# GLA score folding into one summed operand, and a reworked final residual and output send in the two-layer hybrid block

A Trainium2 kernel in raw Bass, reviewed for correctness before it was run.

## The reference

~~~python
import math
import jax, jax.numpy as jnp
from jax import lax
import numpy as np
D_MODEL = 1024
BATCH = 1
SEQ = 512
DEPTH = 2
CTX_LEN = 256
GRID_W = 64
MIX_WIDTH = D_MODEL
GLA_HEADS = 4
GLA_DV = MIX_WIDTH // 2 // GLA_HEADS
GLA_DK = GLA_DV // 2
GLA_RANK = 16
GLA_TAU = 16.0
GLA_CHUNK = 64
GLA_K_W = GLA_HEADS * GLA_DK
GLA_V_W = GLA_HEADS * GLA_DV
FOURIER_GROUPS = 4
FOURIER_WIDTH = MIX_WIDTH // 4
CONV_GROUPS = 4
CONV_WIDTH = MIX_WIDTH - GLA_V_W - FOURIER_WIDTH
CONV_K = 3
FFN_HIDDEN = -(-8 * D_MODEL // (3 * 256)) * 256
RMS_EPS = 1e-6
N_MOD = 6
STATE_COLS = GLA_K_W + GLA_V_W + 2 * GLA_RANK
IN_COLS = STATE_COLS + GLA_K_W + GLA_V_W + FOURIER_WIDTH + 3 * CONV_WIDTH
STATE_SPLITS = [GLA_K_W, GLA_K_W + GLA_V_W, GLA_K_W + GLA_V_W + GLA_RANK]
MAIN_SPLITS = [
    STATE_COLS,
    STATE_COLS + GLA_K_W,
    STATE_COLS + GLA_K_W + GLA_V_W,
    STATE_COLS + GLA_K_W + GLA_V_W + FOURIER_WIDTH,
    STATE_COLS + GLA_K_W + GLA_V_W + FOURIER_WIDTH + CONV_WIDTH,
    STATE_COLS + GLA_K_W + GLA_V_W + FOURIER_WIDTH + 2 * CONV_WIDTH,
]
kernel_name = "hybrid_gla_fourier_conv_dit_block"
def rmsnorm(x, g):
    xf = x.astype(jnp.float32)
    y = xf * lax.rsqrt(jnp.mean(xf * xf, axis=-1, keepdims=True) + RMS_EPS)
    return (y * g.astype(jnp.float32)).astype(x.dtype)
def modulate(h, shift, scale):
    return h * (1 + scale) + shift
def flip(t):
    return jnp.flip(t, axis=1)
def grid_pos_embed(n_tokens, dim, dtype):
    rows = n_tokens // GRID_W
    row = jnp.repeat(jnp.arange(rows, dtype=jnp.float32), GRID_W)
    col = jnp.tile(jnp.arange(GRID_W, dtype=jnp.float32), rows)
    quarter = dim // 4
    freqs = 1.0 / (10000.0 ** (jnp.arange(quarter, dtype=jnp.float32) / quarter))
    def enc(p):
        ang = p[:, None] * freqs[None, :]
        return jnp.concatenate([jnp.sin(ang), jnp.cos(ang)], axis=-1)
    return jnp.concatenate([enc(row), enc(col)], axis=-1).astype(dtype)
def gla_chunked(q, k, v, logg, s0, with_output=True):
    f32 = jnp.float32
    b, l, h, dk = k.shape
    dv = v.shape[-1]
    n = l // GLA_CHUNK
    k = k.astype(f32).reshape(b, n, GLA_CHUNK, h, dk)
    v = v.astype(f32).reshape(b, n, GLA_CHUNK, h, dv)
    g = jnp.cumsum(logg.astype(f32).reshape(b, n, GLA_CHUNK, h, dk), axis=2)
    g_last = g[:, :, -1]
    k_upd = k * jnp.exp(g_last[:, :, None] - g)
    ds = jnp.einsum('bnjhd,bnjhv->nbhdv', k_upd, v)
    decay = jnp.moveaxis(jnp.exp(g_last), 1, 0)
    def step(s, inp):
        dec, d = inp
        return dec[..., None] * s + d, s
    s_final, s_start = lax.scan(step, s0.astype(f32), (decay, ds))
    if not with_output:
        return None, s_final
    q = q.astype(f32).reshape(b, n, GLA_CHUNK, h, dk)
    g_mid = g[:, :, GLA_CHUNK // 2 - 1][:, :, None]
    scores = jnp.einsum('bnihd,bnjhd->bnhij', q * jnp.exp(g - g_mid), k * jnp.exp(g_mid - g))
    mask = jnp.tril(jnp.ones((GLA_CHUNK, GLA_CHUNK), dtype=bool))
    scores = jnp.where(mask, scores, 0.0)
    o_intra = jnp.einsum('bnhij,bnjhv->bnihv', scores, v)
    o_inter = jnp.einsum('bnihd,nbhdv->bnihv', q * jnp.exp(g), s_start)
    return (o_intra + o_inter).reshape(b, l, h, dv), s_final
def gla_state_inputs(p_state, w_dec_f, b_dec_f, w_dec_b, b_dec_b):
    k, v, lr_f, lr_b = jnp.split(p_state, STATE_SPLITS, axis=-1)
    b, l = k.shape[:2]
    k = k.reshape(b, l, GLA_HEADS, GLA_DK)
    v = v.reshape(b, l, GLA_HEADS, GLA_DV)
    logg_f = jax.nn.log_sigmoid((lr_f @ w_dec_f + b_dec_f).astype(jnp.float32)) / GLA_TAU
    logg_b = jax.nn.log_sigmoid((lr_b @ w_dec_b + b_dec_b).astype(jnp.float32)) / GLA_TAU
    return (k, v, logg_f.reshape(b, l, GLA_HEADS, GLA_DK), logg_b.reshape(b, l, GLA_HEADS, GLA_DK))
def zero_state(b):
    return jnp.zeros((b, GLA_HEADS, GLA_DK, GLA_DV), jnp.float32)
def fourier_mix(u):
    b, l, w = u.shape
    uf = u.astype(jnp.float32).reshape(b, l, FOURIER_GROUPS, w // FOURIER_GROUPS)
    y = jnp.fft.fft2(uf, axes=(1, 3), norm="ortho").real
    return y.reshape(b, l, w).astype(u.dtype)
def short_conv(b_gate, c_gate, u, conv_w, conv_b):
    z = c_gate * u
    zp = jnp.pad(z, ((0, 0), (1, 1), (0, 0)))
    y = conv_w[0] * zp[:, :-2] + conv_w[1] * zp[:, 1:-1] + conv_w[2] * zp[:, 2:] + conv_b
    return b_gate * y
def context_states(h, w_in, w_dec_f, b_dec_f, w_dec_b, b_dec_b):
    p_state = h @ w_in[:, :STATE_COLS]
    k, v, gf, gb = gla_state_inputs(p_state, w_dec_f, b_dec_f, w_dec_b, b_dec_b)
    s0 = zero_state(h.shape[0])
    _, s_f = gla_chunked(None, k, v, gf, s0, with_output=False)
    _, s_b = gla_chunked(None, flip(k), flip(v), flip(gb), s0, with_output=False)
    return s_f, s_b
def token_mixer(h, w_in, w_dec_f, b_dec_f, w_dec_b, b_dec_b, gla_norm_w, conv_w, conv_b, w_out, s_f0, s_b0):
    b, l, _ = h.shape
    p = h @ w_in
    p_state, q, r, u_four, b_gate, c_gate, u_conv = jnp.split(p, MAIN_SPLITS, axis=-1)
    k, v, gf, gb = gla_state_inputs(p_state, w_dec_f, b_dec_f, w_dec_b, b_dec_b)
    q = q.reshape(b, l, GLA_HEADS, GLA_DK) * (GLA_DK ** -0.5)
    o_f, s_f = gla_chunked(q, k, v, gf, s_f0)
    o_b, s_b = gla_chunked(flip(q), flip(k), flip(v), flip(gb), s_b0)
    o = o_f + flip(o_b)
    o = o * lax.rsqrt(jnp.mean(o * o, axis=-1, keepdims=True) + RMS_EPS)
    o = o * gla_norm_w.astype(jnp.float32).reshape(GLA_HEADS, GLA_DV)
    y_gla = o.reshape(b, l, GLA_V_W).astype(h.dtype) * jax.nn.silu(r)
    y_four = fourier_mix(u_four)
    y_conv = short_conv(b_gate, c_gate, u_conv, conv_w, conv_b)
    y = jnp.concatenate([y_gla, y_four, y_conv], axis=-1) @ w_out
    return y, s_f, s_b
def ffn_sublayer(x, shift, scale, gate, g_pre, g_post, w_ffn_in, w_ffn_out):
    h = modulate(rmsnorm(x, g_pre), shift, scale)
    a, u = jnp.split(h @ w_ffn_in, 2, axis=-1)
    y = (jax.nn.silu(a) * u) @ w_ffn_out
    return x + gate * rmsnorm(y, g_post)
def setup_inputs(seed: int = 0) -> dict:
    key = jax.random.key(seed)
    ks = jax.random.split(key, 24)
    f32 = jnp.float32
    D = D_MODEL
    def nrm(k, shape, scale):
        return jax.random.normal(k, shape, f32) * scale
    def gain(k, shape):
        return 1.0 + 0.05 * jax.random.normal(k, shape, f32)
    return {
        "x": nrm(ks[0], (BATCH, SEQ, D), 1.0),
        "c": nrm(ks[1], (BATCH, D), 1.0),
        "ctx": nrm(ks[2], (BATCH, CTX_LEN, D), 1.0),
        "c_ctx": nrm(ks[3], (D,), 1.0),
        "w_mod": nrm(ks[4], (DEPTH, D, N_MOD * D), 0.5 * D ** -0.5),
        "b_mod": nrm(ks[5], (DEPTH, N_MOD * D), 0.02),
        "g_mix_pre": gain(ks[6], (DEPTH, D)),
        "g_mix_post": gain(ks[7], (DEPTH, D)),
        "g_ffn_pre": gain(ks[8], (DEPTH, D)),
        "g_ffn_post": gain(ks[9], (DEPTH, D)),
        "w_in": nrm(ks[10], (DEPTH, D, IN_COLS), D ** -0.5),
        "w_dec_f": nrm(ks[11], (DEPTH, GLA_RANK, GLA_K_W), GLA_RANK ** -0.5),
        "b_dec_f": nrm(ks[12], (DEPTH, GLA_K_W), 0.1),
        "w_dec_b": nrm(ks[13], (DEPTH, GLA_RANK, GLA_K_W), GLA_RANK ** -0.5),
        "b_dec_b": nrm(ks[14], (DEPTH, GLA_K_W), 0.1),
        "gla_norm_w": gain(ks[15], (DEPTH, GLA_V_W)),
        "conv_w": nrm(ks[16], (DEPTH, CONV_K, CONV_WIDTH), CONV_K ** -0.5),
        "conv_b": nrm(ks[17], (DEPTH, CONV_WIDTH), 0.02),
        "w_out": nrm(ks[18], (DEPTH, MIX_WIDTH, D), MIX_WIDTH ** -0.5),
        "w_ffn_in": nrm(ks[19], (DEPTH, D, 2 * FFN_HIDDEN), D ** -0.5),
        "w_ffn_out": nrm(ks[20], (DEPTH, FFN_HIDDEN, D), FFN_HIDDEN ** -0.5),
    }
def reference(x, c, ctx, c_ctx, w_mod, b_mod, g_mix_pre, g_mix_post, g_ffn_pre, g_ffn_post,
              w_in, w_dec_f, b_dec_f, w_dec_b, b_dec_b, gla_norm_w, conv_w, conv_b, w_out,
              w_ffn_in, w_ffn_out):
    n_lat = x.shape[1]
    x = x + grid_pos_embed(n_lat, x.shape[-1], x.dtype)[None]
    xc = ctx
    for i in range(DEPTH):
        last = i == DEPTH - 1
        mod_lat = jnp.split((jax.nn.silu(c) @ w_mod[i] + b_mod[i])[:, None, :], N_MOD, axis=-1)
        mod_ctx = jnp.split((jax.nn.silu(c_ctx) @ w_mod[i] + b_mod[i])[None, None, :], N_MOD, axis=-1)
        mix_w = (w_in[i], w_dec_f[i], b_dec_f[i], w_dec_b[i], b_dec_b[i], gla_norm_w[i], conv_w[i], conv_b[i], w_out[i])
        h_lat = modulate(rmsnorm(x, g_mix_pre[i]), mod_lat[0], mod_lat[1])
        h_ctx = modulate(rmsnorm(xc, g_mix_pre[i]), mod_ctx[0], mod_ctx[1])
        if last:
            s_f, s_b = context_states(h_ctx, w_in[i], w_dec_f[i], b_dec_f[i], w_dec_b[i], b_dec_b[i])
        else:
            s0 = zero_state(xc.shape[0])
            y_ctx, s_f, s_b = token_mixer(h_ctx, *mix_w, s0, s0)
            xc = xc + mod_ctx[2] * rmsnorm(y_ctx, g_mix_post[i])
            xc = ffn_sublayer(xc, mod_ctx[3], mod_ctx[4], mod_ctx[5], g_ffn_pre[i], g_ffn_post[i], w_ffn_in[i], w_ffn_out[i])
        y_lat, _, _ = token_mixer(h_lat, *mix_w, s_f, s_b)
        x = x + mod_lat[2] * rmsnorm(y_lat, g_mix_post[i])
        x = ffn_sublayer(x, mod_lat[3], mod_lat[4], mod_lat[5], g_ffn_pre[i], g_ffn_post[i], w_ffn_in[i], w_ffn_out[i])
    return x
_drawn_inputs = setup_inputs
def setup_inputs(seed=0):
    import zlib
    import numpy as np
    out = dict(_drawn_inputs(seed))
    spreads = {}
    factors = {'ctx': 2.79,
     'c_ctx': 4.06,
     'g_mix_post': 3.214,
     'g_ffn_post': 3.18,
     'b_dec_f': 4.914,
     'b_dec_b': 4.862,
     'gla_norm_w': 5.357,
     'conv_b': 8.0}
    for name, (base, spread) in spreads.items():
        noise = np.random.default_rng([zlib.crc32(name.encode()), seed]).standard_normal(out[name].shape)
        drawn = base * np.exp(spread * noise) if base else spread * noise
        out[name] = __import__('jax').numpy.asarray(drawn.astype(out[name].dtype))
    for name, factor in factors.items():
        out[name] = (out[name] * factor).astype(out[name].dtype)
    return out
~~~

## The kernel before

This version passed the check below.

Parts that the change does not touch are left out, as marked.

~~~python
import itertools
from contextlib import ExitStack
import numpy as np
import concourse.bass as bass
from concourse import mybir
from concourse.alu_op_type import AluOpType as ALU
F32 = mybir.dt.float32
F32R = mybir.dt.float32r
I32 = mybir.dt.int32
ACT = mybir.ActivationFunctionType
P = 128
DEPTH, D, SEQ, CTX = 2, 1024, 512, 256
TOK = SEQ + CTX
KT = D // P
TT_ALL, TT_LAT = TOK // P, SEQ // P
HEADS, DK, DV, RANK, CHUNK = 4, 64, 128, 16, 64
HID = 2816 // P
BLOCKS = (8, 8, 6)
EPS = 1e-6
LN_SET = "natural_log_exp_and_others"
KW, VW, FW = HEADS * DK, HEADS * DV, 256
C_LR = KW + VW
C_Q = C_LR + 2 * RANK
C_R = C_Q + KW
C_F = C_R + VW
C_B, C_C, C_U = C_F + FW, C_F + 2 * FW, C_F + 3 * FW
W_IN = ([("lr", 0, C_LR)] + [("k", j, j * P) for j in range(2)] + [("v", j, KW + j * P) for j in range(4)]
# ... lines 28 to 30 left out
STATE_NAMES = ("lr", "k", "v")
STEPS = [(0, 4), (1, 5), (0, 5), (1, 4), (0, 0), (1, 3), (0, 1), (1, 2), (0, 2), (1, 1), (0, 3), (1, 0)]
GROUPS, MW = 3, 2048
MOD_UNIT = {(0, 0): "G0", (0, 1): "N0", (0, 2): "N0", (1, 0): "G0", (1, 1): "G0", (1, 2): "G0"}
X_PIECES = 2
PB, PG, PCW, PCB, PGN, PCOLS = 0, 48, 80, 86, 88, 92
FAST = 4
HALF = TOK // 2
LOW_P, LOW_S = (0, 1, 2, 5, 6), (3, 4)
WHOLE = {0: (1, 1), 1: (1, 2), 6: (2, 2)}
READ_ACT, READ_DVE = (0, 3), (1, 2, 4, 5, 6)
# ... lines 42 to 49 left out
def build_order():
# ... lines 51 to 59 left out
    def tail(L, w):
# ... lines 61 to 63 left out
        piece = lambda *ks: modk(1, w, ks)
        def steps(kind, s, ks):
            if kind == "res":
                order.extend(("res", L, w, s, k) for k in ks)
# ... lines 68 to 73 left out
        if L == 0:
# ... lines 75 to 105 left out
            piece(7)
            steps("res", 1, range(KT))
            order.append(("head", L, w, 1, 0))
            steps("sq", 1, range(KT))
            if w:
                order.append(("keep", 1, 1))
            order.append(("rstd",) + nxt + (1,))
            steps("nrm", 1, range(KT))
            order.extend((("head", L, w, 0, 1), ("mturn", 1, w), ("head", L, w, 1, 1)))
        else:
            order.append(("mean", L, w, 0))
            if more:
                modk(1, 2, (0, 1))
            steps("res", 0, range(KT))
            if more:
                for k in range(KT):
                    steps("sq", 0, (k,))
                    if k < 6:
                        modk(1, 2, (2 + k,))
                order.append(("mturn", 1, 2))
                order.append(("rstd",) + nxt + (0,))
                steps("nrm", 0, range(KT))
                order.extend((("head", L, w, 0, 0), ("head", L, w, 1, 0)))
            else:
                order.append(("send", 0))
    for L in range(DEPTH):
# ... lines 132 to 190 left out
ORDER = build_order()
# ... lines 192 to 221 left out
FULL = ("z", "turn", "suffix", "dstate", "four", "gate", "score", "o", "msq", "mean")
# ... lines 223 to 285 left out
                self.full[e] = kinds[fk]
        self.total = n
    @staticmethod
    def tile_turn(L, tt):
        return tiles_of(L).index(tt) % 2
PLAN = Plan()
PIECES = [e for e in ORDER if e[0] == "modk"]
PIECE = {e: i for i, e in enumerate(PIECES)}
MTURN = {e: i + 1 for i, e in enumerate(x for x in ORDER if x[0] == "mturn")}
LOW_V = (0, 3, 5, 7)
SQ, NRM, RES = ({e: i + 1 for i, e in enumerate(x for x in ORDER if x[0] == kind)} for kind in ("sq", "nrm", "res"))
YN = {e: i + 1 for i, e in enumerate(x for x in ORDER if x[0] == "res" and x[1] == 1 and x[4] % 2)}
IN_PSUM = (("mean", 0, 0, 0), ("mean", 0, 1, 0), ("rstd", 0, 1, 0), ("rstd", 1, 0, 0), ("rstd", 1, 1, 0))
RSTD = {e: i + 1 for i, e in enumerate(x for x in ORDER if x[0] in ("mean", "rstd"))}
LOWS = {e: i + 1 for own in (True, False)
        for i, e in enumerate(x for x in ORDER if x[0] == "nrm" and (x[4] in LOW_V) == own)}
def before_pre(e):
    return ("res",) + ((e[1], 0) if e[2] else (e[1] - 1, 1)) + e[3:]
HALF_SEQ, HALF_CTX = SEQ // 2 + 2, CTX // 2 + 2
def width(c):
    if c[0] == "dft":
        return 2 * HALF_SEQ if c[1] < 4 else 4 * HALF_CTX
    return c[4] * P if c[0] == "fout" else 1024
X_KEPT = (64, 160)
X_BACK = {(0, 0): 32, (0, 1): 64, (1, 0): 96}
CHUNKS = [c for e in ORDER for c in chunks_of(e)]
WIDTH = [width(c) for c in CHUNKS]
RAW, RING = 2, 4
N_CHUNKS = PLAN.total
FIRST_FFN = PLAN.n0[("ffn_in", 0, 0, 0)]
# ... lines 316 to 325 left out
def bass_hybrid_block(nc: bass.Bass, stream, pairs, modw, xT, pos_row, pos_col, cols, wdec, masks, mats, wide, x_keep, out):
    with ExitStack() as ctx:
        def sb(name, shape, dt=F32, stack=None):
            return (stack or ctx).enter_context(nc.sbuf_tensor(name, shape, dt))
        def sem(name):
            return ctx.enter_context(nc.semaphore(name))
# ... lines 332 to 398 left out
        with mix:
# ... lines 400 to 404 left out
            S = sb("S", [P, 2, 12, 2, DV], stack=mix)
            r_s = sb("r_s", [P, 4, TOK], stack=mix)
            early, late = ExitStack(), ExitStack()
            with early:
                lrT = sb("lrT", [33, TOK], stack=early)
                eu = sb("eu", [P, 2, KW], stack=early)
                vst = sb("vst", [P, 2, TOK], stack=early)
                zs = sb("zs", [P, 2, 2 * KW], stack=early)
                cgz = sb("cgz", [P, 2, TOK], stack=early)
                bg = sb("bg", [P, 2, TOK], stack=early)
            uF = vst
            fy = ktok[:, :, :].rearrange("p (c a) b -> p c (a b)", c=2)
            cv = zs[:, :, :].rearrange("p a b -> p (a b)")[:, 0:TOK]
            with late:
                E = sb("E", [P, 2, 2, 3, 2, P], stack=late)
                Pm = sb("Pm", [P, 2, 2, 2, 2, P], stack=late)
                osq = sb("osq", [P, 4 * P], stack=late)
                rb = sb("rb", [P, 2, 4, P], stack=late)
        def ps(name, n):
            return ctx.enter_context(nc.psum_tensor(name, [P, n], F32))
        A = [ps("A0", 1024), ps("A1", 1024)]
        N = ps("N", 1024)
        G = [ps("G0", 512), ps("G1", 512)]
        first_in = [sem(f"first_in{j}") for j in range(KT - 2)]
        apart_in = [sem(f"apart_in{j}") for j in range(4)]
        mod_in, mod_used = [sem(f"mod_in{j}") for j in range(2)], sem("mod_used")
        raw_in = [sem(f"raw_in{j}") for j in range(RAW)]
        hi_done, lo_done, chunk_used = sem("hi_done"), sem("lo_done"), sem("chunk_used")
        free = {u: sem(f"free_{u}") for u in ("A0", "A1", "N0", "N1", "G0", "G1")}
        full = {k: sem(f"full_{k}") for k in FULL}
        one_in, ident_in = sem("one_in"), sem("ident_in")
        par_in, consts_in, x_in, ctx_in, wd_in = (
            sem("par_in"), sem("consts_in"), sem("x_in"), sem("ctx_in"), sem("wd_in"))
        x_kept, x_back, out_sent = sem("x_kept"), sem("x_back"), sem("out_sent")
        eps_set = sem("eps_set")
        csil_zero, csil_ready = sem("csil_zero"), sem("csil_ready")
        lr_ones = sem("lr_ones")
        zneg_ready, zln_ready, ku_ready = sem("zneg_ready"), sem("zln_ready"), sem("ku_ready")
        ab_hi, four_f, four_hi, four_lo = sem("ab_hi"), sem("four_f"), sem("four_hi"), sem("four_lo")
        conv_f, conv_hi, conv_ready = sem("conv_f"), sem("conv_hi"), sem("conv_ready")
        qk_ready = sem("qk_ready")
        osq_ready, orstd_ready, yg_ready, yhi_ready, ylo_ready = (
            sem("osq_ready"), sem("orstd_ready"), sem("yg_ready"), sem("yhi_ready"), sem("ylo_ready"))
        ssq_ready, rstd_ready, xnew_ready, sq_ready, sq_used = (
            sem("ssq_ready"), sem("rstd_ready"), sem("xnew_ready"), sem("sq_ready"), sem("sq_used"))
        haff_ready, hhi_ready = sem("haff_ready"), sem("hhi_ready")
        yn_ready = sem("yn_ready")
        hlo_ready_p, hlo_ready_v = sem("hlo_ready_p"), sem("hlo_ready_v")
        pair_in, sums_ready, f_hi, f_lo, f_used = (
            [sem(f"pair_in{j}") for j in range(2)], sem("sums_ready"), sem("f_hi"), sem("f_lo"), sem("f_used"))
        f_lo_v, f_got, f_sum, f_step = sem("f_lo_v"), sem("f_got"), sem("f_sum"), sem("f_step")
        f_silu, f_gated = sem("f_silu"), sem("f_gated")
        t_sum, t_hi, t_lo, t1_moved, h_whole = sem("t_sum"), sem("t_hi"), sem("t_lo"), sem("t1_moved"), sem("h_whole")
        coef_step, mrow_ready, mod_turned = sem("coef_step"), sem("mrow_ready"), sem("mod_turned")
        ghi_ready, g_ready = sem("ghi_ready"), sem("g_ready")
        dve_step, act_step = sem("dve_step"), sem("act_step")
        def col(L, at, n=1):
            return par[:, L * PCOLS + at:L * PCOLS + at + n]
        def turn(L, tt):
            return tiles_of(L).index(tt) % 2
        def nth(L, tt):
            return 6 * L + tiles_of(L).index(tt)
        def lo_wait(eng, n):
            eng.wait_ge(lo_done, n + 1)
        def read_out(eng, e):
            for u, before in PLAN.before[e]:
                eng.wait_ge(free[u], before + 1)
# ... lines 472 to 501 left out
        def piece_in(p):
# ... lines 503 to 506 left out
            return mod_in[p % 2], 16 * (1 + sum(1 for q in range(p % 2, p, 2) if not apart(q) and not 2 <= q < KT))
        def o_at(b, h):
            pr, hp = divmod(h, 2)
            return A[b][:, hp * 512 + pr * P:hp * 512 + (pr + 1) * P]
        def o_all(b, mean):
            return A[b][:, :].rearrange("p (q m r) -> p q m r", q=2, m=2)[:, :, mean, :]
        def halves_of(L, ch):
# ... lines 514 to 550 left out
        BANKS = [N[:, 0:HALF], N[:, 512:512 + HALF], G[0][:, 0:HALF], G[1][:, 0:HALF],
                 A[0][:, 0:HALF], A[0][:, 512:512 + HALF], A[1][:, 0:HALF], A[1][:, 512:512 + HALF]]
        BANK_UNIT = ("N0", "N1", "G0", "G1", "A0", "A0", "A1", "A1")
# ... lines 554 to 572 left out
        def _(sp):
            sp.dma_start(par[:, :], cols).then_inc(par_in, 16)
            sp.dma_start(one_d[:, :], wide[:, 256:384]).then_inc(one_in, 16)
            def piece(p):
                if apart(p):
                    sp.wait_ge(ylo_ready, 6 + len(tiles_of(1)))
                elif p >= KT:
                    sp.wait_ge(mod_used, max(q for q in range(p) if q % 2 == p % 2 and not apart(q) and not 2 <= q < KT) + 1)
                sp.dma_start(piece_at(p), modw[p]).then_inc(piece_in(p)[0], 16)
            sp.dma_start(posr[:, :, :], pos_row).then_inc(x_in, 16)
            sp.dma_start(posc[:, :, :], pos_col).then_inc(x_in, 16)
            sp.dma_start(x[:, :, 0:SEQ], xT[:, :, 0:SEQ]).then_inc(x_in, 16)
            for p in range(KT):
                if p == X_PIECES:
                    sp.dma_start(x[:, :, SEQ:TOK], xT[:, :, SEQ:TOK]).then_inc(ctx_in, 16)
                    sp.dma_start(ident[:, :], wide[:, 512:640]).then_inc(ident_in, 16)
                piece(p)
# ... lines 590 to 605 left out
            for n in range(N_CHUNKS):
# ... lines 607 to 619 left out
                if n == FIRST_FFN + RING + 1:
                    sp.wait_ge(xnew_ready, KT + RES[("res", 0, 0, 1, KT - 1)])
                    for s in range(0, KT, 4):
                        sp.dma_start(x_keep[:, s:s + 4, :], x[:, s:s + 4, :]).then_inc(x_kept, 16)
                if n == RAW:
                    sp.wait_ge(xnew_ready, KT)
                    sp.wait_ge(ctx_in, 16)
                    for k in range(0, KT, 2):
# ... lines 628 to 636 left out
        def _(pool):
            done = [0]
            def low(n, i=None):
                at = n + 1
                pool.wait_ge(hi_done, at if i is None else 4 * i + at)
                pool.tensor_tensor(w_lo[:, n % RING, 0:WIDTH[n]], raw[:, n % RAW, 0:WIDTH[n]],
                                   w_hi[:, n % RING, 0:WIDTH[n]].bitcast(F32), ALU.subtract).then_inc(lo_done, 1)
            def low_until(end):
                while done[0] < end:
# ... lines 646 to 648 left out
                    if rounds > 1:
                        with pool.Fori(0, rounds, 1) as i:
                            for j in range(4):
                                low(n + j, i)
                        n += 4 * rounds
                    for m in range(n, same):
                        low(m)
                    done[0] = same
            for e in ORDER:
                if e[0] == "res" and e in YN:
                    low_until(min(N_CHUNKS, PLAN.n0[e] + RING - 1))
                    k, (t0, t1, _) = e[4], span(e)
                    pool.wait_ge(rstd_ready, RSTD[("mean",) + e[1:4]])
                    pool.tensor_tensor(y[:, k, t0:t1], y[:, k, t0:t1], rstd[:, t0:t1], ALU.mult).then_inc(yn_ready, 1)
                if e[0] == "fold":
                    low_until(PLAN.n0[("wout", e[1])])
                    T = tokens(e[1])
                    for ch in range(2):
                        pool.wait_ge(four_hi, 2 * e[1] + ch + 1)
                        pool.tensor_tensor(h_lo[:, 4 + ch, 0:T], fy[:, ch, 0:T], h_hi[:, 4 + ch, 0:T].bitcast(F32),
                                           ALU.subtract).then_inc(four_lo, 1)
                if e[0] == "fast":
                    low_until(n_out(e[2]))
                    for pair in fast_pairs(e[2]):
                        q = pair - FAST
                        for pos in LOW_P:
                            lo = f_weight(w_lo, q, pos)
                            src = A_raw(q, *WHOLE[pos]) if pos in WHOLE else ring_f(q, pos)
                            pool.wait_ge(f_hi, 7 * q + pos + 1)
                            if pos == 2:
                                pool.wait_ge(sums_ready, 4 * q + 4)
                            pool.tensor_tensor(lo, src, f_weight(w_hi, q, pos).bitcast(F32), ALU.subtract).then_inc(f_lo, 1)
                if e[0] == "nrm" and e[4] not in LOW_V:
                    low_until(PLAN.n0[e] + (RAW if PLAN.n0[e] == 0 else RING - 1))
                    k, (t0, t1, _) = e[4], span(e)
                    pool.wait_ge(hhi_ready, NRM[e])
                    pool.tensor_tensor(h_lo[:, k, t0:t1], y[:, k, t0:t1], h_hi[:, k, t0:t1].bitcast(F32),
                                       ALU.subtract).then_inc(hlo_ready_p, 1)
            low_until(N_CHUNKS)
        @block.tensor
        def _(pe):
# ... lines 690 to 707 left out
            H = (h_hi, h_lo)
            for e in ORDER:
# ... lines 710 to 736 left out
                elif kind == "head":
# ... lines 738 to 742 left out
                    if s == 0:
                        if w == 0:
                            pe.wait_ge(free[f"A{j}"], PLAN.acc[to][j])
                        else:
                            unit_free(to)
# ... lines 748 to 758 left out
                elif kind == "z":
# ... lines 760 to 764 left out
                    pe.matmul(unit_of(e), lrT[0:33, tt * P:(tt + 1) * P], wd[:, :],
                              start=True, stop=True).then_inc(full["z"], 1)
                elif kind == "turn":
                    unit_free(e)
# ... lines 769 to 840 left out
                elif kind == "score":
                    tt = e[2]
                    b = turn(L, tt)
                    unit_free(e)
                    pe.wait_ge(qk_ready, 2 * (nth(L, tt) + 1))
                    for g in range(2):
                        for pr in range(2):
                            for hp in range(2):
                                row = slice(hp * 64, hp * 64 + 64)
                                o = hp * 512 + (g * 2 + pr) * P
                                m = pe.matmul(N[:, o:o + P], E[row, b, g, 1, pr, :], E[row, b, g, 0, pr, :], start=True, stop=True)
                    m.then_inc(full["score"], 1)
                elif kind == "o":
                    tt = e[2]
                    b = turn(L, tt)
                    unit_free(e)
                    read_out(pe, ("score", L, tt))
                    read_out(pe, ("dstate", L, 11))
                    for pr in range(2):
                        for g in range(2):
                            for hp in range(2):
                                h = 2 * pr + hp
                                pe.matmul(o_at(b, h), vtok[:, tt, h * DV:(h + 1) * DV], Pm[:, b, hp, g, pr, :],
                                          start=(g == 0), stop=False)
                        for g in range(2):
                            for c in range(2):
                                for hp in range(2):
                                    row = slice(hp * 64, hp * 64 + 64)
                                    m = pe.matmul(o_at(b, 2 * pr + hp)[:, c * 64:c * 64 + 64], S[row, g, 2 * tt + c, pr, :],
                                                  E[row, b, g, 2, pr, c * 64:c * 64 + 64], start=False,
                                                  stop=(g == 1 and c == 1))
                    m.then_inc(full["o"], 1)
                elif kind == "msq":
                    b = turn(L, e[2])
                    pe.wait_ge(osq_ready, nth(L, e[2]) + 1)
                    for hp in range(2):
                        m = pe.matmul(A[b][:, hp * 512 + 256:hp * 512 + 512], one_v[:, :], osq[:, hp * 256:(hp + 1) * 256],
                                      start=True, stop=True)
                    m.then_inc(full["msq"], 1)
# ... lines 880 to 950 left out
                elif kind == "mean":
# ... lines 952 to 954 left out
                    pe.matmul(sum_bank(e), one_d[:, :], ssq[:, t0:t1],
                              start=True, stop=True).then_inc(full["mean"], 1)
                elif kind == "sq":
                    s, k = e[3:]
# ... lines 959 to 965 left out
        def _(act):
            steps = [0]
            def link(ins):
                steps[0] += 1
                ins.then_inc(act_step, 1)
                act.wait_ge(act_step, steps[0])
            def high(n, i=None, per=4, width=None):
                if n >= N_CHUNKS:
                    return
                r = 16 * (n // RAW + 1)
                act.wait_ge(raw_in[n % RAW], r if i is None else (16 * per // RAW) * i + r)
                width = width or (WIDTH[n] if i is None else 1024)
                src = raw[:, n % RAW, 0:width]
                if n >= RING:
                    act.wait_ge(chunk_used, n - RING + 1 if i is None else per * i + (n - RING + 1))
                act.activation(w_hi[:, n % RING, 0:width], src, ACT.Copy).then_inc(hi_done, 1)
            def normalise(e, used):
                u, b = PLAN.before[used][0]
                to = rstd_at(e)
                if e in IN_PSUM:
                    link(act.activation(to, to, ACT.Ln, bias=eps[:, 0:1]))
                else:
                    act.activation(to, sum_bank(e), ACT.Ln, bias=eps[:, 0:1]).then_inc(free[u], 1)
                    act.wait_ge(free[u], b + 1)
                act.activation(to, to, ACT.Exp, scale=-0.5).then_inc(rstd_ready, 1)
            act.wait_ge(par_in, 16)
            act.wait_ge(csil_zero, 1)
            act.activation(csil[:, :, 0:2], par[:, DEPTH * PCOLS:DEPTH * PCOLS + 16].rearrange("p (v k) -> p k v", v=2),
                           ACT.Silu).then_inc(csil_ready, 1)
            act.preload_act_table_set(LN_SET)
            act.wait_ge(eps_set, 1)
            def fast_hi(q, pos):
# ... lines 998 to 1054 left out
            for e in ORDER:
# ... lines 1056 to 1067 left out
                elif kind == "proj":
                    name, j, _ = W_IN[e[2]]
                    T = tokens(L, name)
# ... lines 1071 to 1092 left out
                elif kind == "z":
# ... lines 1094 to 1096 left out
                    link(act.activation(zs[:, b, :], zs[:, b, :], ACT.Exp))
                    act.activation(zs[:, b, :], zs[:, b, :], ACT.Ln, bias=1.0).then_inc(zln_ready, 1)
                elif kind == "turn":
                    j = e[2]
# ... lines 1101 to 1146 left out
                elif kind == "o":
                    b = turn(L, e[2])
                    act.wait_ge(full["o"], PLAN.full[e])
                    if tiles_of(L).index(e[2]) >= 1:
                        act.wait_ge(full["msq"], nth(L, e[2]))
                    act.activation(osq[:, :].rearrange("p (q r) -> p q r", q=2), o_all(b, 0), ACT.Square).then_inc(osq_ready, 1)
                    if 1 <= tiles_of(L).index(e[2]) < 3:
                        for j in range(2):
                            high(PLAN.n0[("wout", L)] + 2 * tiles_of(L).index(e[2]) - 2 + j)
                elif kind == "msq":
# ... lines 1157 to 1162 left out
                    link(act.activation(flat, o_all(b, 1), ACT.Ln, bias=eps[:, 0:1]))
                    act.activation(flat, flat, ACT.Exp, scale=-0.5).then_inc(orstd_ready, 1)
                    act.wait_ge(yg_ready, q + 1)
                    act.activation(y_all(h_hi, e[2]), rb[:, b, :, :].rearrange("p (q r) t -> p q r t", q=2), ACT.Copy).then_inc(yhi_ready, 1)
# ... lines 1167 to 1173 left out
                elif kind == "ffn_in" and L == 0:
                    act.preload_act_table_set("silu_and_others")
                    for q in range(FAST):
# ... lines 1177 to 1184 left out
                        if q == 0:
                            act.wait_ge(hlo_ready_v, LOWS[("nrm", 0, 1, 1, LOW_V[-1])])
                            for k in LOW_V:
                                for t0, t1, v in segments(TOK)[1:]:
                                    act.activation(y[:, k, t0:t1], y[:, k, t0:t1], ACT.Identity,
                                                   bias=coef[:, 0, 3, k, v:v + 1]).then_inc(h_whole, 1)
                        if q < 2:
                            high(c + 1 + RING)
# ... lines 1193 to 1238 left out
                elif kind == "mean":
                    if e[2] and e[3] == 0:
                        act.preload_act_table_set(LN_SET)
                    act.wait_ge(full["mean"], PLAN.full[e])
                    normalise(e, e)
                elif kind == "sq":
# ... lines 1245 to 1247 left out
                    if first and s:
                        act.wait_ge(ctx_in, 16)
                    act.wait_ge(xnew_ready, k + 1 if first else KT + RES[before_pre(e)])
                    if s and k:
                        act.wait_ge(sq_used, SQ[e] - min(k, 4))
# ... lines 1253 to 1258 left out
                elif kind == "nrm":
# ... lines 1260 to 1267 left out
                    if e[1:4] == (0, 1, 0) and k in LOW_V:
                        act.activation(y[:, k, t0:t1], affine_at(e), ACT.Identity,
                                       bias=coef[:, L, 3, k, v:v + 1]).then_inc(h_whole, 1)
                elif e == ("head", -1, 1, 0, 0):
                    for j in range(RAW, RING):
                        high(j)
                elif kind == "keep":
                    s = e[2]
                    t0, t1, _ = parts(("nrm", L, 0))[s]
                    act.wait_ge(xnew_ready, KT + RES[("res", 0, 1, s, KT - 1)])
                    for k in range(0, KT, 4):
                        act.dma_start(x_keep[:, k:k + 4, t0:t1], x[:, k:k + 4, t0:t1]).then_inc(x_kept, 16)
                elif kind == "send":
                    for k in range(0, KT, 2):
                        act.wait_ge(xnew_ready, KT + RES[("res", 1, 1, 0, k + 1)])
                        act.dma_start(out[:, k:k + 2, :], x[:, k:k + 2, 0:SEQ]).then_inc(out_sent, 16)
                    act.wait_ge(out_sent, 16 * (KT // 2))
        @block.vector
        def _(dve):
            steps = [0]
            def link(ins):
                steps[0] += 1
                ins.then_inc(dve_step, 1)
                dve.wait_ge(dve_step, steps[0])
            marks = itertools.count()
            def marked(done):
                m = next(marks)
                dve.memset(mark[:, m:m + 1], 0.0).then_inc(done, 1)
            dve.memset(eps[:, :], EPS).then_inc(eps_set, 1)
            dve.memset(csil[:, :, :], 0.0).then_inc(csil_zero, 1)
            dve.memset(coef[:, 0, 0, 0, :], 0.0).then_inc(g_ready, 1)
# ... lines 1299 to 1350 left out
            def fast_pair(b, q, last):
# ... lines 1352 to 1360 left out
                dve.wait_ge(g_ready, q + FAST + 1)
                dve.tensor_tensor(sil[:, lo_half], part, bank(q, 1), ALU.add).then_inc(f_sum, 1)
                dve.wait_ge(f_used, at + 3)
                dve.wait_ge(f_sum, summed(q, 1))
                dve.tensor_tensor(part, part, bank(q, 2), ALU.add).then_inc(f_sum, 1)
                if not last:
                    dve.wait_ge(f_used, at + 4)
# ... lines 1368 to 1372 left out
                dve.wait_ge(f_used, at + 5)
                dve.tensor_tensor(part, part, bank(q, 4), ALU.add).then_inc(f_sum, 1)
                if not last:
                    weight_sum(q + 1, 4)
# ... lines 1377 to 1380 left out
                dve.wait_ge(f_used, at + 6)
                dve.tensor_tensor(sil[:, hi_half], sil[:, hi_half], bank(q, 5), ALU.add).then_inc(f_sum, 1)
                if not last:
                    weight_sum(q + 1, 5)
                    sum_low(q + 1, 4)
                dve.wait_ge(f_used, at + 7)
                dve.tensor_tensor(up[:, lo_half], part, bank(q, 6), ALU.add).then_inc(f_sum, 1)
                dve.wait_ge(f_silu, q + 1)
                dve.wait_ge(f_sum, summed(q, 6))
# ... lines 1390 to 1393 left out
            for e in ORDER:
                kind, L = e[0], e[1]
                n0 = PLAN.n0[e]
                if kind == "pos":
                    dve.wait_ge(x_in, 48)
                    for k in range(KT):
                        p = posr[:, k, :].rearrange("p (r c) -> p r c", c=1).to_broadcast([P, 8, 64]) if k < 4 else \
                            posc[:, k - 4:k - 3, :].to_broadcast([P, 8, 64])
                        xk = x[:, k, 0:SEQ].rearrange("p (r c) -> p r c", r=8)
                        dve.tensor_tensor(xk, xk, p, ALU.add).then_inc(xnew_ready, 1)
                elif kind == "mturn":
                    g, unit = e[2], MOD_UNIT[e[1:]]
# ... lines 1406 to 1410 left out
                elif kind == "proj":
                    name, j, _ = W_IN[e[2]]
                    T = tokens(L, name)
# ... lines 1414 to 1475 left out
                elif kind == "dft":
                    T = tokens(L)
# ... lines 1478 to 1487 left out
                elif kind == "fold":
                    for ch in range(2):
                        u, before = PLAN.before[("dft", L, 0)][ch]
                        dve.wait_ge(free[u], before + 1)
                        spans = ((0, SEQ), (SEQ, CTX))[:1 if L else 2]
                        for t0, n in spans:
                            cos, sin = fy[:, ch, t0 + 1:t0 + n // 2], fy[:, ch, t0 + n - 1:t0 + n // 2:-1]
                            m = dve.tensor_tensor(cos, cos, sin, ALU.add)
                        link(m)
                        for t0, n in spans:
                            cos, sin = fy[:, ch, t0 + 1:t0 + n // 2], fy[:, ch, t0 + n - 1:t0 + n // 2:-1]
                            m = dve.scalar_tensor_tensor(sin, sin, -2.0, cos, ALU.mult, ALU.add)
                        m.then_inc(four_f, 1)
                elif kind == "gate":
                    tt, g = e[2], e[3]
                    b = turn(L, tt)
                    if tiles_of(L).index(tt) == 0 and g == 0:
                        link(dve.memset(Pm[:, :, :, :, :, :], 0.0))
                    read_out(dve, e)
                    q_, k_ = qT[:, :, tt * P:(tt + 1) * P], kT[:, :, tt * P:(tt + 1) * P]
                    dve.tensor_tensor(E[:, b, g, 0, :, :], E[:, b, g, 0, :, :], q_, ALU.mult)
                    dve.tensor_tensor(E[:, b, g, 1, :, :], E[:, b, g, 1, :, :], k_, ALU.mult)
                    dve.tensor_tensor(E[:, b, g, 2, :, :], E[:, b, g, 2, :, :], q_, ALU.mult).then_inc(qk_ready, 1)
                elif kind == "score":
                    b = turn(L, e[2])
                    dve.wait_ge(full["score"], PLAN.full[e])
                    if tiles_of(L).index(e[2]) >= 2:
                        dve.wait_ge(full["o"], nth(L, e[2]) - 1)
                    for hp in range(2):
                        for g in range(2):
                            m = dve.copy_predicated(Pm[:, b, hp, g, :, :],
                                                    mask[:, g:g + 1, :].to_broadcast([P, 2, P]),
                                                    N[:, hp * 512 + g * 256:hp * 512 + (g + 1) * 256].rearrange("p (r t) -> p r t", r=2))
                        m.then_inc(free[f"N{hp}"], 1)
                elif kind == "msq":
                    tt = e[2]
                    b, q = turn(L, tt), nth(L, tt)
                    dve.wait_ge(orstd_ready, q + 1)
                    flat = rb[:, b, :, :].rearrange("p (q r) t -> p q (r t)", q=2)
                    m = dve.tensor_tensor(flat, o_all(b, 0), flat, ALU.mult)
                    m.then_inc(free[f"A{b}"], 1)
                    read_out(dve, ("o", L, tt))
                    for h in range(HEADS):
                        at = (h % 2) * 2 + h // 2
                        m = dve.scalar_tensor_tensor(rb[:, b, at, :], rb[:, b, at, :], col(L, PGN + h),
                                                     r_s[:, h, tt * P:(tt + 1) * P], ALU.mult, ALU.mult)
                    m.then_inc(yg_ready, 1)
# ... lines 1535 to 1546 left out
                elif kind in ("wout", "ffn_out"):
# ... lines 1548 to 1564 left out
                    else:
                        square = N[:, 512:512 + t1 - t0].rearrange("p (a t) -> p a t", a=1)
                        total = sqb[:, 1:2, t0:t1]
                        for j in range(KT):
# ... lines 1569 to 1573 left out
                            else:
                                link(m)
                                dve.tensor_tensor(square, src, ym, ALU.mult).then_inc(free[f"A{j % 2}"], 1)
                                dve.wait_ge(free[f"A{j % 2}"], PLAN.acc[e][j % 2] + j // 2 + 1)
                            dve.tensor_tensor(total, square, total, ALU.add).then_inc(ssq_ready, 1)
                            dve.wait_ge(ssq_ready, sums + j + 1)
                elif kind == "take":
# ... lines 1581 to 1583 left out
                    ym, src = y[:, m, t0:t1], A[m % 2][:, t0:t1]
                    dve.wait_ge(chunk_used, PLAN.n0[late] + 1)
                    square = N[:, 512:512 + t1 - t0]
                    if w:
                        dve.tensor_tensor(ym, src, ym, ALU.add).then_inc(free[f"A{m % 2}"], 1)
                        read_out(dve, late)
                        link(dve.tensor_tensor(square, ym, ym, ALU.mult))
# ... lines 1591 to 1594 left out
                    dve.wait_ge(ssq_ready, sums_before(L, w) + KT + m)
                    dve.tensor_tensor(ssq[:, t0:t1], square, ssq[:, t0:t1], ALU.add).then_inc(ssq_ready, 1)
                elif kind == "ffn_in" and L == 0:
                    for q in range(FAST):
# ... lines 1599 to 1636 left out
                            gp = bass.ds(2 * i + q, 1)
                            dve.tensor_tensor(g_lo[:, gp, 0:T], sqb[:, 0:1, 0:T], g_hi[:, gp, 0:T].bitcast(F32),
                                              ALU.subtract).then_inc(g_ready, 1)
                elif kind == "res":
                    w, s, k = e[2:]
                    t0, t1, v = span(e)
                    if k == 0:
                        if (L, w) in X_BACK:
                            dve.wait_ge(x_back, X_BACK[L, w])
                        dve.wait_ge(rstd_ready, RSTD[("mean", L, w, s)])
                    gate = coef[:, L, 3 * w + 2, k, v:v + 1]
                    mean = ("mean", L, w, s)
                    if mean in IN_PSUM:
                        link(dve.scalar_tensor_tensor(scaled[k % 2], y[:, k, t0:t1], gate, rstd_at(mean), ALU.mult, ALU.mult))
                        dve.tensor_tensor(x[:, k, t0:t1], scaled[k % 2], x[:, k, t0:t1], ALU.add).then_inc(xnew_ready, 1)
                    else:
                        if e in YN:
                            dve.wait_ge(yn_ready, YN[e])
                        else:
                            link(dve.tensor_tensor(y[:, k, t0:t1], y[:, k, t0:t1], rstd[:, t0:t1], ALU.mult))
                        dve.scalar_tensor_tensor(x[:, k, t0:t1], y[:, k, t0:t1], gate, x[:, k, t0:t1], ALU.mult,
                                                 ALU.add).then_inc(xnew_ready, 1)
                elif kind == "nrm":
                    w, s, k = e[2:]
                    t0, t1, v = span(e)
                    if k == 0:
                        dve.wait_ge(rstd_ready, RSTD[("rstd", L, w, s)])
                    at = ("rstd", L, w, s)
                    if e[1:4] == (0, 1, 0) and k in LOW_V[2:]:
# ... lines 1666 to 1719 left out
def constants():
# ... lines 1721 to 1737 left out
    row, c = np.repeat(np.arange(rows, dtype=np.float32), 64), np.tile(np.arange(64, dtype=np.float32), rows)
# ... lines 1739 to 1745 left out
def kernel(**inputs):
# ... lines 1747 to 1777 left out
    args = [nc.dram_tensor(k, v.shape, _mybir.dt.from_np(v.dtype), kind="ExternalInput").ap() for k, v in arrays.items()]
    args.append(nc.dram_tensor("x_keep", (P, KT, TOK), F32, kind="Internal").ap())
    args.append(nc.dram_tensor("out_0_dram", (P, KT, SEQ), F32, kind="ExternalOutput").ap())
# ... lines 1781 to 1785 left out
~~~

## The change

The change adds the masked forward and backward scores on the vector engine into `Ps`, so that the `o` step needs one value matmul per head instead of two. It keeps the last mean's reciprocal root in PSUM for the vector engine, with an SBUF copy for the Pool engine. The last residual takes even feature tiles first while Pool prepares the odd ones. Each finished tile is then sent out by its own DMA.

~~~diff
--- before.py
+++ after.py
@@ -115,9 +115,9 @@
         else:
             order.append(("mean", L, w, 0))
             if more:
                 modk(1, 2, (0, 1))
-            steps("res", 0, range(KT))
+            steps("res", 0, range(KT) if more else (0, 2, 4, 6, 1, 3, 5, 7))
             if more:
                 for k in range(KT):
                     steps("sq", 0, (k,))
                     if k < 6:
@@ -294,9 +294,9 @@
 MTURN = {e: i + 1 for i, e in enumerate(x for x in ORDER if x[0] == "mturn")}
 LOW_V = (0, 3, 5, 7)
 SQ, NRM, RES = ({e: i + 1 for i, e in enumerate(x for x in ORDER if x[0] == kind)} for kind in ("sq", "nrm", "res"))
 YN = {e: i + 1 for i, e in enumerate(x for x in ORDER if x[0] == "res" and x[1] == 1 and x[4] % 2)}
-IN_PSUM = (("mean", 0, 0, 0), ("mean", 0, 1, 0), ("rstd", 0, 1, 0), ("rstd", 1, 0, 0), ("rstd", 1, 1, 0))
+IN_PSUM = (("mean", 0, 0, 0), ("mean", 0, 1, 0), ("mean", 1, 1, 0), ("rstd", 0, 1, 0), ("rstd", 1, 0, 0), ("rstd", 1, 1, 0))
 RSTD = {e: i + 1 for i, e in enumerate(x for x in ORDER if x[0] in ("mean", "rstd"))}
 LOWS = {e: i + 1 for own in (True, False)
         for i, e in enumerate(x for x in ORDER if x[0] == "nrm" and (x[4] in LOW_V) == own)}
 def before_pre(e):
@@ -416,9 +416,10 @@
             fy = ktok[:, :, :].rearrange("p (c a) b -> p c (a b)", c=2)
             cv = zs[:, :, :].rearrange("p a b -> p (a b)")[:, 0:TOK]
             with late:
                 E = sb("E", [P, 2, 2, 3, 2, P], stack=late)
-                Pm = sb("Pm", [P, 2, 2, 2, 2, P], stack=late)
+                Pm = sb("Pm", [P, 2, 2, 2, P], stack=late)
+                Ps = sb("Ps", [P, 2, 2, 2, P], stack=late)
                 osq = sb("osq", [P, 4 * P], stack=late)
                 rb = sb("rb", [P, 2, 4, P], stack=late)
         def ps(name, n):
             return ctx.enter_context(nc.psum_tensor(name, [P, n], F32))
@@ -447,9 +448,10 @@
             sem("osq_ready"), sem("orstd_ready"), sem("yg_ready"), sem("yhi_ready"), sem("ylo_ready"))
         ssq_ready, rstd_ready, xnew_ready, sq_ready, sq_used = (
             sem("ssq_ready"), sem("rstd_ready"), sem("xnew_ready"), sem("sq_ready"), sem("sq_used"))
         haff_ready, hhi_ready = sem("haff_ready"), sem("hhi_ready")
-        yn_ready = sem("yn_ready")
+        yn_ready, rstd_copied = sem("yn_ready"), sem("rstd_copied")
+        p_ready = sem("p_ready")
         hlo_ready_p, hlo_ready_v = sem("hlo_ready_p"), sem("hlo_ready_v")
         pair_in, sums_ready, f_hi, f_lo, f_used = (
             [sem(f"pair_in{j}") for j in range(2)], sem("sums_ready"), sem("f_hi"), sem("f_lo"), sem("f_used"))
         f_lo_v, f_got, f_sum, f_step = sem("f_lo_v"), sem("f_got"), sem("f_sum"), sem("f_step")
@@ -657,9 +659,12 @@
             for e in ORDER:
                 if e[0] == "res" and e in YN:
                     low_until(min(N_CHUNKS, PLAN.n0[e] + RING - 1))
                     k, (t0, t1, _) = e[4], span(e)
-                    pool.wait_ge(rstd_ready, RSTD[("mean",) + e[1:4]])
+                    if e[2]:
+                        pool.wait_ge(rstd_copied, 1)
+                    else:
+                        pool.wait_ge(rstd_ready, RSTD[("mean",) + e[1:4]])
                     pool.tensor_tensor(y[:, k, t0:t1], y[:, k, t0:t1], rstd[:, t0:t1], ALU.mult).then_inc(yn_ready, 1)
                 if e[0] == "fold":
                     low_until(PLAN.n0[("wout", e[1])])
                     T = tokens(e[1])
@@ -855,14 +860,14 @@
                     b = turn(L, tt)
                     unit_free(e)
                     read_out(pe, ("score", L, tt))
                     read_out(pe, ("dstate", L, 11))
+                    pe.wait_ge(p_ready, nth(L, tt) + 1)
                     for pr in range(2):
-                        for g in range(2):
-                            for hp in range(2):
-                                h = 2 * pr + hp
-                                pe.matmul(o_at(b, h), vtok[:, tt, h * DV:(h + 1) * DV], Pm[:, b, hp, g, pr, :],
-                                          start=(g == 0), stop=False)
+                        for hp in range(2):
+                            h = 2 * pr + hp
+                            pe.matmul(o_at(b, h), vtok[:, tt, h * DV:(h + 1) * DV], Ps[:, b, hp, pr, :],
+                                      start=True, stop=False)
                         for g in range(2):
                             for c in range(2):
                                 for hp in range(2):
                                     row = slice(hp * 64, hp * 64 + 64)
@@ -981,8 +986,13 @@
                 act.activation(w_hi[:, n % RING, 0:width], src, ACT.Copy).then_inc(hi_done, 1)
             def normalise(e, used):
                 u, b = PLAN.before[used][0]
                 to = rstd_at(e)
+                if e == ("mean", 1, 1, 0):
+                    link(act.activation(rstd[:, 0:SEQ], to, ACT.Ln, bias=eps[:, 0:1]))
+                    act.activation(to, rstd[:, 0:SEQ], ACT.Exp, scale=-0.5).then_inc(rstd_ready, 1)
+                    act.activation(rstd[:, 0:SEQ], rstd[:, 0:SEQ], ACT.Exp, scale=-0.5).then_inc(rstd_copied, 1)
+                    return
                 if e in IN_PSUM:
                     link(act.activation(to, to, ACT.Ln, bias=eps[:, 0:1]))
                 else:
                     act.activation(to, sum_bank(e), ACT.Ln, bias=eps[:, 0:1]).then_inc(free[u], 1)
@@ -1277,12 +1287,12 @@
                     act.wait_ge(xnew_ready, KT + RES[("res", 0, 1, s, KT - 1)])
                     for k in range(0, KT, 4):
                         act.dma_start(x_keep[:, k:k + 4, t0:t1], x[:, k:k + 4, t0:t1]).then_inc(x_kept, 16)
                 elif kind == "send":
-                    for k in range(0, KT, 2):
-                        act.wait_ge(xnew_ready, KT + RES[("res", 1, 1, 0, k + 1)])
-                        act.dma_start(out[:, k:k + 2, :], x[:, k:k + 2, 0:SEQ]).then_inc(out_sent, 16)
-                    act.wait_ge(out_sent, 16 * (KT // 2))
+                    for k in (0, 2, 4, 6, 1, 3, 5, 7):
+                        act.wait_ge(xnew_ready, KT + RES[("res", 1, 1, 0, k)])
+                        act.dma_start(out[:, k:k + 1, :], x[:, k:k + 1, 0:SEQ]).then_inc(out_sent, 16)
+                    act.wait_ge(out_sent, 16 * KT)
         @block.vector
         def _(dve):
             steps = [0]
             def link(ins):
@@ -1501,9 +1511,9 @@
                 elif kind == "gate":
                     tt, g = e[2], e[3]
                     b = turn(L, tt)
                     if tiles_of(L).index(tt) == 0 and g == 0:
-                        link(dve.memset(Pm[:, :, :, :, :, :], 0.0))
+                        link(dve.memset(Pm[:, :, :, :, :], 0.0))
                     read_out(dve, e)
                     q_, k_ = qT[:, :, tt * P:(tt + 1) * P], kT[:, :, tt * P:(tt + 1) * P]
                     dve.tensor_tensor(E[:, b, g, 0, :, :], E[:, b, g, 0, :, :], q_, ALU.mult)
                     dve.tensor_tensor(E[:, b, g, 1, :, :], E[:, b, g, 1, :, :], k_, ALU.mult)
@@ -1514,12 +1524,14 @@
                     if tiles_of(L).index(e[2]) >= 2:
                         dve.wait_ge(full["o"], nth(L, e[2]) - 1)
                     for hp in range(2):
                         for g in range(2):
-                            m = dve.copy_predicated(Pm[:, b, hp, g, :, :],
+                            m = dve.copy_predicated(Pm[:, hp, g, :, :],
                                                     mask[:, g:g + 1, :].to_broadcast([P, 2, P]),
                                                     N[:, hp * 512 + g * 256:hp * 512 + (g + 1) * 256].rearrange("p (r t) -> p r t", r=2))
                         m.then_inc(free[f"N{hp}"], 1)
+                    read_out(dve, e)
+                    dve.tensor_tensor(Ps[:, b, :, :, :], Pm[:, :, 0, :, :], Pm[:, :, 1, :, :], ALU.add).then_inc(p_ready, 1)
                 elif kind == "msq":
                     tt = e[2]
                     b, q = turn(L, tt), nth(L, tt)
                     dve.wait_ge(orstd_ready, q + 1)
@@ -1645,9 +1657,9 @@
                             dve.wait_ge(x_back, X_BACK[L, w])
                         dve.wait_ge(rstd_ready, RSTD[("mean", L, w, s)])
                     gate = coef[:, L, 3 * w + 2, k, v:v + 1]
                     mean = ("mean", L, w, s)
-                    if mean in IN_PSUM:
+                    if mean in IN_PSUM and e not in YN:
                         link(dve.scalar_tensor_tensor(scaled[k % 2], y[:, k, t0:t1], gate, rstd_at(mean), ALU.mult, ALU.mult))
                         dve.tensor_tensor(x[:, k, t0:t1], scaled[k % 2], x[:, k, t0:t1], ALU.add).then_inc(xnew_ready, 1)
                     else:
                         if e in YN:
~~~

## The check

The check is the build for the chip, then a run in the instruction-level simulator with its race detector on. The run must end, and the outputs must be finite and agree with the reference within bounds. The ways it can end:

A. it passes
B. a data race: two accesses to the same memory (SBUF, PSUM or DRAM) that nothing orders, a PSUM bank conflict among them
C. a semaphore race: a wait that different increments can meet, or an increment or clear that is not ordered with a wait and can change what the wait sees
D. deadlock or hang: instructions wait on each other for ever, whether the build finds the cycle, the simulator stops, or the run times out
E. NaN or inf turns up in an output or on the way
F. wrong values: finite, but they differ from the reference by more than the check allows
G. a read of memory that was never written or still holds another tile's data, or an access out of bounds
H. the build refuses the kernel: no space, an operand or instruction that the hardware rules do not allow, or a check of the builder such as low-precision accumulation
I. the chip stops the program with an error

## The review, before the run

**Least trusted: the last residual's scratch, `scaled[k % 2]`.** The even branch writes `scaled[k % 2]`, links, then reads it in `x[...] = scaled[k % 2] + x`.
- With k = 0, 1, 2, ... the two halves alternated. The link of k+1 proved that the add of k had finished before k+2 wrote the same half again.
- The new order is `(0, 2, 4, 6, 1, 3, 5, 7)`, and `mean in IN_PSUM and e not in YN` admits only even k. All four trips therefore use `scaled[0]`.
- The add of k=0 increments only `xnew_ready`, which the vector engine does not wait on. The multiply of k=2 then overwrites `scaled[0]` with no wait between. The same happens for 2 to 4 and 4 to 6.
- This is a write after a read on one in-order queue, so the values would probably be right. Whether the detector accepts program order alone is the open question.
- The older code guards this kind of hazard. `dve.wait_ge(f_sum, summed(q, 1))` stands before `part` is overwritten after the add that read it. `marked` also gives every marker its own column.

**Same pattern on ScalarE.** In the new `normalise` branch the second activation reads `rstd[:, 0:SEQ]` into `to`, and the third overwrites `rstd[:, 0:SEQ]` in place. Only the Ln is linked. `rstd_ready` is raised between the two but ScalarE does not wait on it.

**Pm, now single.** `Ps = Pm[g=0] + Pm[g=1]` reads Pm, and the next tile's `copy_predicated` writes it. If that tile's `gate` follows this `score` on the vector queue, `qk_ready` then `full["score"]` orders the two. The full order is not shown, so this is likely but not proved.

**Checked and found sound:**
- Copies to add: `read_out(dve, e)` waits for the N0 and N1 releases, which the last copy of each `hp` raises.
- `p_ready`: one increment per `score`. PE waits for `nth + 1`, which is 1..6 in layer 0 and 7..10 in layer 1.
- `Ps[b]` reuse: for tile index 2 and up, `full["o"] >= nth - 1` is the `o` of two tiles earlier, the last reader of that half.
- SBUF: Pm was 2048 floats per partition. Pm plus Ps is 1024 + 1024, so `osq` and `rb` keep their places. Ps is written in full before PE reads it, so dropping its memset is harmless.
- Pm zeros outside the masks persist, since only masked positions are ever written.
- PSUM groups: per bank (`hp`), the pr=0 group ends before pr=1 issues `start=True`. The page "PSUM — Partial Sum Buffer" in the Trainium skill says such a start clears the bank's written-bits but not its data, so the finished columns survive.
- Mathematics: V times (Pf + Pb) equals the two former products, apart from rounding.
- `rstd_copied`: one increment, waited for as 1 by Pool, only for `e[2]` true. Pool's odd tiles number 5..8 in `yn_ready`, following ORDER.
- `rstd_ready`: raised after `to` is written. k=0 still comes first, so the vector wait precedes every PSUM read.
- `free` of the mean's unit is no longer raised, but no PE step follows the last mean.
- Table set: Ln and both Exps are in `LN_SET`, preloaded for this mean.
- Send: eight DMAs of 16 give 128 = `16 * KT`. Each waits on its own `RES` index in the same order.
- `scaled` and `sum_bank` are not shown. The other `IN_PSUM` means are also s=0, 512 columns wide, so shapes should fit. An overlap between the two for this mean is a small risk.

The wait counts give no deadlock. The numerics are unchanged in kind. What remains is reuse on one engine without a wait: certain in `scaled[0]`, direct in `rstd`. The alternating scratch looks like a guard that the even-first order has defeated.

A 0.42, B 0.48, C 0.01, D 0.02, E 0.01, F 0.03, G 0.01, H 0.01, I 0.01.

Forecast: B

## The result

The version failed with a data race.

~~~text
RaceCondition: Single-core race (core 0)
WRITE(A0) without proper synchronization with prior op READ(A0) which is DVE instruction #1109, but this WRITE is only synchronized with DVE instructions through #1108.
Prior Instruction I-13577 : DVE TensorTensor wait:S[dve_step]>=127 out=[dt.float32@x_set:[[6144, 128], [1, 512]]] in=[dt.float32@A0_set:[[1024, 128], [1, 512]], dt.float32@x_set:[[6144, 128], [1, 512]]] op=AluOpType.add  update:S[xnew_ready]++1
Current Instruction I-13578 : DVE TensorScalarPtr out=[dt.float32@A0_set:[[1024, 128], [1, 512]]] in=[dt.float32@y_set+1536:[[6144, 128], [1, 512]], dt.float32@coef_set+180:[[192, 128], [1, 1]], dt.float32@N_set:[[1024, 128], [1, 512]]] op0=AluOpType.mult reverse0=False op1=AluOpType.mult reverse1=False apply_transpose=False is_tensor_scalar_addr=False is_scalar_tensor_tensor=True is_tensor_tensor_scan=False negate_second_output=False  update:S[dve_step]++1
~~~

## The repair

A later version passed the same check. Against the failing version:

~~~diff
--- before.py
+++ after.py
@@ -1653,20 +1653,20 @@
                     w, s, k = e[2:]
                     t0, t1, v = span(e)
                     if k == 0:
                         if (L, w) in X_BACK:
                             dve.wait_ge(x_back, X_BACK[L, w])
                         dve.wait_ge(rstd_ready, RSTD[("mean", L, w, s)])
                     gate = coef[:, L, 3 * w + 2, k, v:v + 1]
                     mean = ("mean", L, w, s)
                     if mean in IN_PSUM and e not in YN:
-                        link(dve.scalar_tensor_tensor(scaled[k % 2], y[:, k, t0:t1], gate, rstd_at(mean), ALU.mult, ALU.mult))
-                        dve.tensor_tensor(x[:, k, t0:t1], scaled[k % 2], x[:, k, t0:t1], ALU.add).then_inc(xnew_ready, 1)
+                        link(dve.scalar_tensor_tensor(scaled[(k // 2 if mean == ("mean", 1, 1, 0) else k) % 2], y[:, k, t0:t1], gate, rstd_at(mean), ALU.mult, ALU.mult))
+                        dve.tensor_tensor(x[:, k, t0:t1], scaled[(k // 2 if mean == ("mean", 1, 1, 0) else k) % 2], x[:, k, t0:t1], ALU.add).then_inc(xnew_ready, 1)
                     else:
                         if e in YN:
                             dve.wait_ge(yn_ready, YN[e])
                         else:
                             link(dve.tensor_tensor(y[:, k, t0:t1], y[:, k, t0:t1], rstd[:, t0:t1], ALU.mult))
                         dve.scalar_tensor_tensor(x[:, k, t0:t1], y[:, k, t0:t1], gate, x[:, k, t0:t1], ALU.mult,
                                                  ALU.add).then_inc(xnew_ready, 1)
                 elif kind == "nrm":
                     w, s, k = e[2:]
~~~

## Why

**The fault.** The change makes the last mean take the scratch branch of `res`, but only for even `k`. `IN_PSUM` gains `("mean", 1, 1, 0)`, and the test becomes `if mean in IN_PSUM and e not in YN:`. `YN` holds every layer-1 `res` with odd `k`, so the branch runs for k = 0, 2, 4, 6. Its scratch is still chosen by `scaled[k % 2]`, which is `scaled[0]` on all four trips.

**The message, decoded.**
- The current instruction reads `y_set+1536`. With 768 tokens per feature tile, that is k = 2.
- It reads `coef_set+180`. A row of 192 gives 96 per layer, 16 per modulation and 2 per tile: 96 + 5·16 + 2·2 = 180. That is layer 1, modulation `3 * w + 2` = 5 (so w = 1), k = 2, v = 0. This is the multiply of k = 2.
- The prior instruction adds `A0_set` into `x_set` at offset 0. This is the add of k = 0.
- Both touch the first 512 columns of `A0_set`, so `scaled[0]` lies in PSUM tensor A0.

**The order of events.** The multiply of k = 0 writes `scaled[0]` and is linked, so the add waits on `dve_step` and is safe. The add reads `scaled[0]` and raises only `xnew_ready`, for which the vector engine does not wait before the next multiply. The multiply of k = 2 follows directly and overwrites the same columns. The last wait covers DVE work through #1108, by the code the k = 0 multiply. The read is #1109. The detector does not take program order on one engine as ordering for this write after a read.

**Why the other means do not fail.** In layer 0, `e not in YN` is always true, so no tile is filtered out, and with k in the order 0 to 7 (the lines that set it for these two means are not printed) the halves alternate. The link of the k+1 multiply comes after the add of k and before the multiply of k+2, so it covers that add. The earlier version never used `scaled` for the last mean.

**The tile order is not the root.** By the code, the natural order 0 to 7 would also race under this filter. An odd trip has only `dve.wait_ge(yn_ready, YN[e])`, which Pool raises, and Pool's product does not wait for the add (not run). The filter breaks the alternation; the new order puts the two accesses next to each other.

**The repair.** For the last mean the index becomes `k // 2`, giving halves 0, 1, 0, 1. The k = 4 multiply reuses `scaled[0]` only after the link of the k = 2 multiply, which follows the add of k = 0. The same holds for k = 6 and k = 2. No wait is added: the reuse moves behind a wait that already existed, on a DVE instruction later than the add, and the check took that wait as covering the add. The other means must keep `k`, since `k // 2` there would put k = 0 and k = 1 on one half (not run).

**Unrelated.** The repair leaves untouched `Pm`, `Ps`, `p_ready`, `rstd_copied`, the new branch of `normalise` and the per-tile sends, and it passed. None of them was a fault for this check.

**Not settled.** The in-place `rstd` activations on ScalarE look alike and were accepted; nothing printed shows why.

## On a chip

Harm on a chip is not shown. The Trainium skill's page "VectorE: DVE Perf Modes" measures stale data between unsynchronised Vector instructions only for a read after a write, while this is a write after a read on one in-order queue. The finding rests on the race detector.

## The review in hindsight

The forecast was right. The deciding step was listing the trips: "`mean in IN_PSUM and e not in YN` admits only even k. All four trips therefore use `scaled[0]`", then noting that the add raises only `xnew_ready`. The guard `dve.wait_ge(f_sum, summed(q, 1))` in the same kernel was not good evidence that program order alone would not be accepted: it stands before an in-place overwrite of `part`, and the in-place overwrite of `rstd` passed without such a wait.

One flaw: "a guard that the even-first order has defeated" names the wrong half of the change. The filter `e not in YN` leaves only even indices in any order, and an odd trip's only DVE wait, `yn_ready`, does not cover the earlier add. Reading the odd branch would have shown that, by the code, restoring the old order would not help (not run).

The in-place `rstd` sequence was also counted towards B as "direct". The repaired version kept it and passed, so it added nothing to the case. The doubt over `Pm` also came to nothing in that run.

## What to carry to other kernels

When a branch starts to skip some loop indices, recompute every rotating buffer index over the trips that remain: `k % 2` alternates only while successive trips differ in parity. For each reuse, look for a wait before the next write that cannot be met until the last read has finished; a wait that merely stands between the two, as `yn_ready` would in the natural order, does not count. The race detector here refused a write after a read on one engine when the reader's completion had not been waited for, even with the two instructions back to back in program order.
